# A change to a kernel

A Trainium2 kernel in raw Bass. Each change is traced through the code before it is run; then its result is given, and at the end why.

## The inputs

From the reference program:

~~~python
D_MODEL = 2048
BATCH = 1
SEQ = 256
DEPTH = 1
MLA_HEADS = 8
QK_NOPE = 128
QK_ROPE = 64
V_HEAD = 128
Q_LORA = 512
KV_LORA = 512
ROPE_THETA = 10000.0
Q_BLOCK = 128
GDN_HEADS = 8
GDN_DK = 128
GDN_DV = 128
CONV_WIDTH = 4
CHUNK = 64
GDN_QK = GDN_HEADS * GDN_DK
GDN_V = GDN_HEADS * GDN_DV
CONV_CH = 2 * GDN_QK + GDN_V
D_FF = ((8 * D_MODEL // 3 + 255) // 256) * 256
EPS = 1e-6
IN_SIZES = (Q_LORA, KV_LORA, QK_ROPE, GDN_QK, GDN_QK, GDN_V, GDN_V, GDN_HEADS, GDN_HEADS, 2 * D_MODEL)
IN_WIDTH = Q_LORA + KV_LORA + QK_ROPE + 2 * GDN_QK + 2 * GDN_V + 2 * GDN_HEADS + 2 * D_MODEL
GRID_W = 64
MIX_WIDTH = D_MODEL
CONV_WIDTH_2 = MIX_WIDTH // 2
NA_HEADS = 16
NA_HEAD_DIM = (MIX_WIDTH - CONV_WIDTH_2) // NA_HEADS
NA_WIDTH = NA_HEADS * NA_HEAD_DIM
CONV_KERNEL = 31
WIN_ROWS_MAX = 8
WIN_COLS = 16
D_FF_2 = 4 * D_MODEL
IN_COLS = 2 * CONV_WIDTH_2 + 3 * NA_WIDTH
RMS_EPS = 1e-6
LN_EPS = 1e-5
NEG_INF = -1e30
_drawn_inputs = setup_inputs
def setup_inputs(seed=0):
    out = dict(first_inputs(seed))
    for name, value in second_inputs(seed + 1).items():
        if name != "x":
            out[name + "_2"] = value
    return out
def setup_inputs(seed=0):
    import zlib
    import numpy as np
    out = dict(_drawn_inputs(seed))
    spreads = {}
    factors = {'b_ada': 4.874,
     'norm_mix': 8.0,
     'norm_ffn': 8.0,
     'q_a_norm': 8.0,
     'kv_a_norm': 8.0,
     'gdn_norm': 8.0,
     'b_dw_2': 4.215,
     'conv_ln_b_2': 7.949,
     'rpb_2': 8.0}
    for name, (base, spread) in spreads.items():
        noise = np.random.default_rng([zlib.crc32(name.encode()), seed]).standard_normal(out[name].shape)
        drawn = base * np.exp(spread * noise) if base else spread * noise
        out[name] = jnp.asarray(drawn.astype(out[name].dtype))
    for name, factor in factors.items():
        out[name] = (out[name] * factor).astype(out[name].dtype)
    return out
~~~

## The kernel

This version passes the check below. Parts that the changes do not touch are left out, as marked.

~~~python
import numpy as np
import concourse.bass as bass
from concourse import mybir
from contextlib import ExitStack
T = 256
NRAW, NEARLY, NHL = 5, 8, 3
LAG, EVLAG, AHEAD = 3, 4, 2
N_TILES = 6848
N_ADA = 192
LATE = [(2, 0), (2, 1), (3, 1), (4, 1), (3, 0), (4, 0), (5, 0), (5, 1)]
WOUT_ORDER = [8, 9, 10, 11, 12, 0, 1, 2, 3, 4, 5, 6, 7, 13, 14, 15]
GROUPS = 4
ROWS_AHEAD = 2
DIRECT = 16
HAND = 4
TAPS = (5, 10)
# ... lines 17 to 63 left out
    def wait_ge(self, *signals):
        for s in signals:
            if s is None:
                continue
            if isinstance(s, list):
                self.wait_ge(*s)
            elif s[1] > self.passed.get(s[0], 0):
                self.e.wait_ge(self.sem[s[0]], s[1])
                self.passed[s[0]] = s[1]
class Walk:
# ... lines 74 to 79 left out
    def do(self, step, sem, *a, n=1, **k):
        at = self.count.get(sem, 0)
        self.count[sem] = at + n
        if step in self.mine:
            self.mine[step](*a, **(dict(k, at=at) if n > 1 else k))
        return (sem, at + n)
    def load(self, step, sem, *a, **k):
        at = self.count.get(sem, 0)
# ... lines 88 to 93 left out
    def later(self, gen, lag=0, gap=LAG):
        self.pending.append([self.tile + lag, gen, gap])
# ... lines 96 to 113 left out
    def need(self, lst, i):
        while lst[i] is None:
            self.force()
        return lst[i]
# ... lines 118 to 121 left out
    def __init__(self, walk, items, free=None):
        self.walk, self.items = walk, items
        self.free = [free for _ in items]
        self.idle = list(range(len(items)))
    def get(self):
        while not self.idle:
            self.walk.force()
        i = self.idle.pop(0)
        return i, self.items[i], self.free[i]
    def release(self, i, *signals):
        self.free[i] = list(signals)
        assert i not in self.idle
        self.idle.append(i)
# ... lines 135 to 159 left out
def program(nc, xT, pos, cols_d, consts_d, wada, wst, bias_d, gain_d, out, log):
# ... lines 161 to 166 left out
    add, sub, mult = ALU.add, ALU.subtract, ALU.mult
    ctx = ExitStack()
    with ctx:
# ... lines 170 to 176 left out
        H2 = sb("H2", [128, 16, 512], f32r)
# ... lines 178 to 183 left out
        TV = sb("TV", [128, 4, 256])
        TE = sb("TE", [128, 3, 256])
        RS = sb("RS", [128, 3, 256])
        SQ = sb("SQ", [128, 2, 256])
        ADA = sb("ADA", [128, 1024])
        X = sb("X", [128, 16, 256])
        B1 = sb("B1", [128, 24, 256])
        B2 = sb("B2", [128, 24, 256])
        B3 = sb("B3", [128, 8, 256])
        BANK = [ctx.enter_context(nc.psum_tensor(f"BK{i}", [128, 512], f32)) for i in range(8)]
        S = {n: ctx.enter_context(nc.semaphore("s_" + n)) for n in SIGNALS + LOADS}
        def raw_at(slot):
            return RAW[:, slot, :] if slot < NRAW else EARLY[:, slot - NRAW, :]
        def col(name, j=0, w=1):
            return CO[:, COLS[name][0] + j:COLS[name][0] + j + w]
# ... lines 199 to 207 left out
        def m28(x):
            return x.rearrange("p (m h) -> p m h", m=2)
# ... lines 210 to 216 left out
        KPE, COS, SIN, F, Q = (B3[:, i, :] for i in (0, 2, 3, 4, 5))
        KPES = (B3[:, 0, :], B3[:, 1, :])
        BA, GS = B3[:, 4, :], B3[:, 5, :]
        def gs(o, w=16):
            return GS[:, o:o + w]
        BA_T, BETA, SPX, SPE, GG, GC, GL, BG, DK = (gs(0, 32), gs(32), gs(48), gs(64), gs(80), gs(96), gs(112), gs(128), gs(144))
# ... lines 223 to 229 left out
        CR = B2[:, 16:24, :].rearrange("p a t -> p (a t)")
        XSQ = B1[:, 0:16, :]
# ... lines 232 to 251 left out
        def sync(e):
# ... lines 253 to 265 left out
            def load_ada(slot, i, split):
                q.wait_ge(split)
                e.dma_start(raw_at(slot), wada[i]).then_inc(S[f"raw{slot}"], 16)
            def load_unit(slot, u, split):
                q.wait_ge(split)
# ... lines 271 to 274 left out
            def load_gain(free):
                q.wait_ge(free)
                e.dma_start(GAIN, gain_d.rearrange("(a n) -> a n", a=1).broadcast_to([128, 2048])).then_inc(S["gain"], 16)
# ... lines 278 to 283 left out
        def tensor(e):
# ... lines 285 to 322 left out
            def stat_add(bk, t, first, last, square, free):
                q.wait_ge(square, free)
                e.matmul(bk[:, 0:256], cn("ones"), t, start=first, stop=last).then_inc(S["st_p"], 1)
            def stat_sum(bk, tail, squares, free):
# ... lines 327 to 331 left out
                r.then_inc(S["st_p"], 1)
# ... lines 333 to 337 left out
            def acc2_sum(bk, squares, free):
                q.wait_ge(squares, free)
                e.matmul(bk[:, 0:256], cn("ones"), ACC2, start=True, stop=True).then_inc(S["st_p"], 1)
# ... lines 341 to 343 left out
            def kpe_swap(bk, ready, free):
                q.wait_ge(ready, free)
                e.matmul(bk[:, 0:256], cn("ident", -64, 64), KPE, start=True, stop=True).then_inc(S["ev_p"], 1)
# ... lines 347 to 355 left out
            def row_sum(bk, n, t, first, last, square, free):
                q.wait_ge(square, free)
# ... lines 358 to 408 left out
            def mla_scores(bk, qb, o, qn, kn, qp, qt, kt, pt, kpe, free):
                q.wait_ge(qt, kt, pt, kpe, free)
# ... lines 411 to 437 left out
            def conv_square_sum(bk, a, square, free):
                q.wait_ge(square, free)
# ... lines 440 to 447 left out
        def scalar(e):
            q = Engine(e, S)
            def c_sigmoid(cols):
                q.wait_ge(cols)
                e.activation(SC[:, 16:32], col("c", 0, 16), ACT.Sigmoid).then_inc(S["pre_a"], 1)
# ... lines 453 to 455 left out
            def modulated(j, mod, x):
                q.wait_ge(mod, x)
                e.activation(HF[j], X[:, j, :], ACT.Identity, bias=MOD[:, j:j + 1], scale=SC[:, 32 + j:33 + j]).then_inc(S["ev_a"], 1)
            def hi(u, slot, raw, used):
                q.wait_ge(raw, used)
                e.activation(HI[:, u % NHL, :], raw_at(slot), ACT.Copy).then_inc(S["hi"], 1)
            def copy_sum(dst, src, done, free):
                q.wait_ge(done, free)
                e.activation(dst, src, ACT.Copy).then_inc(S["ev_a"], 1)
            def split_hi(hi, src, bias, scale, ready, free):
                q.wait_ge(ready, free)
                if bias is not None:
                    e.activation(hi, src, ACT.Identity, bias=bias).then_inc(S["ev_a"], 1)
                else:
                    e.activation(hi, src, ACT.Copy, scale=1.0 if scale is None else scale).then_inc(S["ev_a"], 1)
            def tanh(dst, src, scale, ready, free=None):
                q.wait_ge(ready, free)
                e.activation(dst, src, ACT.Tanh, scale=scale).then_inc(S["ev_a"], 1)
            def sigmoid(dst, src, ready, free):
                q.wait_ge(ready, free)
                e.activation(dst, src, ACT.Sigmoid).then_inc(S["ev_a"], 1)
            def square(dst, src, ready, free):
                q.wait_ge(ready, free)
                e.activation(dst, src, ACT.Square).then_inc(S["st_a"], 1)
            def square_sum(c, src, ready):
                q.wait_ge(ready)
                e.activation(SQT[c], src, ACT.Square, accum_out=SUMT[:, c:c + 1]).then_inc(S["st_a"], 1)
            def gained(dst, src, scale, ready):
                q.wait_ge(ready)
                e.activation(dst, src, ACT.Copy, scale=scale).then_inc(S["ev_a"], 1)
            def root_table():
                e.preload_act_table_set("natural_log_exp_and_others")
            def root_guess(y, src, scale, eps, ready, at):
                q.wait_ge(ready)
                e.activation(y, src, ACT.Ln, scale=scale, bias=CO[0:y.shape[0], eps:eps + 1]).then_inc(S["st_a"], 1)
                q.wait_ge(("st_a", at + 1))
                e.activation(y, y, ACT.Exp, scale=-0.5).then_inc(S["st_a"], 1)
            def sine(dst, src, ready, before=None):
                q.wait_ge(ready, before)
# ... lines 495 to 501 stand in the diff
                e.activation(SPE, SPE, ACT.Exp, scale=-1.0).then_inc(S["l2_a"], 1)
                q.wait_ge(("l2_a", at + 1))
                e.activation(SPE, SPE, ACT.Ln, bias=1.0).then_inc(S["l2_a"], 1)
                e.activation(EA, col("A_log", 0, 8), ACT.Exp).then_inc(S["l2_a"], 1)
            def gate_exp(ready, at):
                q.wait_ge(ready)
                e.activation(DK, DK, ACT.Exp).then_inc(S["l2_a"], 1)
                e.activation(BG, GC, ACT.Exp).then_inc(S["l2_a"], 1)
            def row_square(t, src, ready, free):
                q.wait_ge(ready, free)
                e.activation(t, src, ACT.Square).then_inc(S["l2_a"], 1)
# ... lines 513 to 515 left out
            def padded(dst, bk, done, free, at):
                q.wait_ge(done, free)
                e.activation(dst[0:64, 0, :], bk[0:64, 0:256], ACT.Copy).then_inc(S["at_a"], 1)
                e.activation(dst[64:128, 1, :], bk[64:128, 0:256], ACT.Copy).then_inc(S["at_a"], 1)
            def soft_scale(p, c, share):
                q.wait_ge(share)
                e.activation(p, p, ACT.Copy, scale=SM[:, c + 2:c + 3]).then_inc(S["at_a"], 1)
            def tap_first(dst, src, o, ready, weights):
                q.wait_ge(ready, weights)
                e.activation(dst, src, ACT.Copy, scale=CO[:, o + 3:o + 4]).then_inc(S["ev_a"], 1)
            def conv_first(j, ready, free, weights):
                q.wait_ge(ready, free, weights)
                o = COLS["w_dw"][0] + 31 * j
                e.activation(CA[j], UP[:, j, 0:256], ACT.Identity, bias=col("b_dw", j), scale=CO[:, o:o + 1]).then_inc(S["cv_a"], 1)
            def turned_rows(dst, src, scale, done, free):
                q.wait_ge(done, free)
                for m in range(2):
                    r = e.activation(dst[:, m, :].rearrange("p (s n) -> p s n", s=3)[:, 0:3:2, :], m2h(src[:, 128 * m:128 * m + 128]), ACT.Copy, scale=scale[:, m:m + 1])
                r.then_inc(S["at_a"], 1)
            def turned(dst, src, done, free):
                q.wait_ge(done, free)
# ... lines 537 to 540 left out
            def g_copy(dst, src, done, free):
                q.wait_ge(done, free)
                e.activation(dst, src, ACT.Copy).then_inc(S["gd_a"], 1)
            def conv_square(a, ready):
                q.wait_ge(ready)
                e.activation(B1[:, a:a + 4, :], B1[:, 9 + a:13 + a, :], ACT.Square).then_inc(S["cv_a"], 1)
            def conv_affine(t, j, ready, free):
                q.wait_ge(ready, free)
                e.activation(t, CA[j], ACT.Identity, scale=col("ln_g", j), bias=col("ln_b", j)).then_inc(S["cv_a"], 1)
            def conv_tanh(y, t, ready, free):
                q.wait_ge(ready, free)
                e.activation(y, t, ACT.Tanh, scale=0.5).then_inc(S["cv_a"], 1)
# ... lines 553 to 555 left out
        def vector(e):
            q = Engine(e, S)
            def c_silu(ready, cols):
                q.wait_ge(ready, cols)
                e.tensor_tensor(SC[:, 0:16], SC[:, 16:32], col("c", 0, 16), mult).then_inc(S["pre_v"], 1)
            def halve(name, n, cols):
                q.wait_ge(cols)
                e.tensor_scalar(col(name, 0, n), col(name, 0, n), 0.5, None, mult).then_inc(S["pre_v"], 1)
            def norm_product(cols):
                q.wait_ge(cols)
                e.tensor_tensor(FP, col("final_norm", 0, 16), col("pre_mix", 0, 16), mult).then_inc(S["pre_v"], 1)
# ... lines 567 to 569 left out
            def unit_dot(slot, row, dst, start, raw, ready):
                q.wait_ge(raw, ready)
                e.tensor_tensor_reduce(raw_at(slot), raw_at(slot), row, 1.0, start, mult, add, dst).then_inc(S["ada"], 1)
            def x_scaled(j, norm, x):
                q.wait_ge(norm, x)
                e.tensor_tensor(X[:, j, :], X[:, j, :], RS[:, 0, :], mult).then_inc(S["ad_v"], 1)
            def mod_row(j, sums, cols):
                q.wait_ge(sums, cols)
                e.scalar_tensor_tensor(SC[:, 32 + j:33 + j], MOD[:, 16 + j:17 + j], 1.0, col("norm_mix", j), add, mult).then_inc(S["mod_v"], 1)
            def lo(u, slot, hi, used):
                q.wait_ge(hi, used)
                e.tensor_tensor(LO[:, u % NHL, :], raw_at(slot), HI[:, u % NHL, :].bitcast(f32), sub).then_inc(S["lo"], 1)
            def sum_halves(dst, bk, t, copied, free):
                q.wait_ge(copied, free)
                e.tensor_tensor(dst, bk[:, 0:256], t, add).then_inc(S["ev_v"], 1)
            def angle(pos_in, consts, at):
# ... lines 586 to 590 left out
                e.tensor_scalar(Q, F, float(1.0 / (2 * np.pi)), 12582912.0, mult, add).then_inc(S["pre_v"], 1)
                q.wait_ge(("pre_v", at + 3))
                e.tensor_scalar(Q, Q, 12582912.0, None, sub).then_inc(S["pre_v"], 1)
            def angle_turn(i, before):
                q.wait_ge(before)
                e.scalar_tensor_tensor(F, Q, -turns[i], F, mult, add).then_inc(S["pre_v"], 1)
# ... lines 597 to 599 left out
            def angle_cos(before, at):
# ... lines 601 to 603 left out
                e.tensor_scalar(Q, Q, -1.0, float(np.pi / 2), mult, add).then_inc(S["pre_v"], 1)
            def split_lo(lo, src, hi, bias, scale, ready):
                q.wait_ge(ready)
                if bias is not None:
                    e.scalar_tensor_tensor(lo, src, bias, hi.bitcast(f32), add, sub).then_inc(S["ev_v"], 1)
                elif scale is not None:
                    e.scalar_tensor_tensor(lo, src, scale, hi.bitcast(f32), mult, sub).then_inc(S["ev_v"], 1)
                else:
                    e.tensor_tensor(lo, src, hi.bitcast(f32), sub).then_inc(S["ev_v"], 1)
            def tensors(dst, a, b, op, ready, free=None):
                q.wait_ge(ready, free)
                e.tensor_tensor(dst, a, b, op).then_inc(S["ev_v"], 1)
            def scaled(dst, a, scalar, b, op0, op1, ready, free=None):
                q.wait_ge(ready, free)
                e.scalar_tensor_tensor(dst, a, scalar, b, op0, op1).then_inc(S["ev_v"], 1)
            def root_half(t, src, scale, eps, logged):
                q.wait_ge(logged)
                e.tensor_scalar(t, src, -0.5 * scale, -0.5 * eps, mult, add).then_inc(S["st_v"], 1)
            def root_out(y, t, half, guess, at):
                q.wait_ge(half, guess)
# ... lines 624 to 627 left out
                e.scalar_tensor_tensor(y, t, 1.5, y, add, mult).then_inc(S["st_v"], 1)
            def total(ready):
                q.wait_ge(ready)
                e.tensor_reduce(VT, SUMT.rearrange("p (m g) -> p m g", m=2), AX, add).then_inc(S["st_v"], 1)
            def stat_product(dst, a, b, ready):
                q.wait_ge(ready)
                e.tensor_tensor(dst, a, b, mult).then_inc(S["st_v"], 1)
            def gain(scale, normname, a, b, mod, cols, free):
                q.wait_ge(mod, cols, free)
                e.scalar_tensor_tensor(SC[:, 32 + a:32 + b], MOD[:, 16 * scale + a:16 * scale + b], 1.0, col(normname, a, b - a), add, mult).then_inc(S["ad_v"], 1)
# ... lines 638 to 643 stand in the diff
            def rope_cos(dst, src, turned, free):
                q.wait_ge(turned, free)
                e.tensor_tensor(dst, src, COS, mult).then_inc(S["ev_v"], 1)
            def rope_sin(dst, t, bk, turned, cos, free, at):
                q.wait_ge(turned, cos, free)
                e.tensor_tensor(t, bk[:, 0:256], SIN, mult).then_inc(S["ev_v"], 1)
                q.wait_ge(("ev_v", at + 1))
                e.tensor_tensor(dst, dst, t, add).then_inc(S["ev_v"], 1)
            def taps(dst, t, o, first, at):
                q.wait_ge(first)
                for s in (1, 2, 3):
                    q.wait_ge(("ev_v", at + s - 1) if s > 1 else None)
                    e.scalar_tensor_tensor(dst[:, s:256], t[:, 0:256 - s], CO[:, o + 3 - s:o + 4 - s], dst[:, s:256], mult, add).then_inc(S["ev_v"], 1)
            def ba_copy(bk, turned, free):
                q.wait_ge(turned, free)
                e.tensor_copy(BA_T.rearrange("p (m h) -> p m h", m=2), bk[:, 0:256].rearrange("p (m n) -> p m n", m=2)[:, :, 64:80]).then_inc(S["l2_v"], 1)
            def softplus_in(ready, at):
                q.wait_ge(ready)
                e.tensor_tensor(m28(SPX), BA_T.rearrange("p (m h) -> p m h", m=2)[:, :, 8:16], col("dt_bias", 0, 8).unsqueeze(1).broadcast_to([128, 2, 8]), add).then_inc(S["l2_v"], 1)
                q.wait_ge(("l2_v", at + 1))
                e.scalar_tensor_tensor(SPE, SPX, -1.0, SPX, mult, ALU.max).then_inc(S["l2_v"], 1)
            def decay_log(soft, at):
                q.wait_ge(soft)
                e.scalar_tensor_tensor(SPX, SPX, 0.0, SPE, ALU.max, add).then_inc(S["l2_v"], 1)
                q.wait_ge(("l2_v", at + 1))
                e.scalar_tensor_tensor(m28(GG), m28(SPX), -1.0, EA.unsqueeze(1).broadcast_to([128, 2, 8]), mult, mult).then_inc(S["l2_v"], 1)
            def cumulated(bk, summed, at):
                q.wait_ge(summed)
                e.tensor_copy(GC, bk[:, 0:16]).then_inc(S["l2_v"], 1)
# ... lines 673 to 680 stand in the diff
                e.scalar_tensor_tensor(B1[:, j, :], B1[:, j, :], scale, bk[:, 256 * i:256 * i + 256], mult, mult).then_inc(S["l2_v"], 1)
            def mla_mask(p, ps, qb, scores, free):
                q.wait_ge(scores, free)
                e.scalar_tensor_tensor(p, ps, 192.0 ** -0.5, cn("mm", 128 - 128 * qb, 256), mult, add).then_inc(S["at_v"], 1)
            def na_mask(p, ps, i, scores, bias, free):
                q.wait_ge(scores, bias, free)
                e.scalar_tensor_tensor(p, ps, RQ[:, i % 2:i % 2 + 1], BB[i % 4], mult, add).then_inc(S["at_v"], 1)
# ... lines 688 to 700 left out
            def soft_share(c, grown):
                q.wait_ge(grown)
# ... lines 703 to 714 left out
            def g_lower(grown):
                q.wait_ge(grown)
# ... lines 717 to 728 left out
            def g_less(dst, bk, done, more=None):
                q.wait_ge(done, more)
# ... lines 731 to 734 left out
            def g_queries(hg, tt, grown, q_in, free):
                q.wait_ge(grown, q_in, free)
                e.tensor_tensor(h4(QG), B1[:, 4 * hg:4 * hg + 4, tt], h4(EG), mult).then_inc(S["gd_v"], 1)
            def g_carry(bk, r0, state, out_done, at):
                q.wait_ge(state, out_done)
                for h in range(4):
                    e.scalar_tensor_tensor(hx(SS, h), hx(SS, h), EG[:, 128 * h + r0 + 63:128 * h + r0 + 64], bk[:, 128 * h:128 * h + 128], mult, add).then_inc(S["gd_v"], 1)
# ... lines 742 to 744 left out
            def conv_tap(j, i, before):
                q.wait_ge(before)
                o = COLS["w_dw"][0] + 31 * j
                e.scalar_tensor_tensor(CA[j], UP[:, j, i:i + 256], CO[:, o + i:o + i + 1], CA[j], mult, add).then_inc(S["cv_v"], 1)
            def conv_mean(bk, summed, free):
                q.wait_ge(summed, free)
                e.tensor_scalar(MEAN, bk[:, 0:256], 1.0 / 1024, None, mult).then_inc(S["cv_v"], 1)
            def conv_rows(a, b, op, ready):
                q.wait_ge(ready)
                e.tensor_tensor(B1[:, 9 + a:13 + a, :], B1[:, 9 + a:13 + a, :], b.unsqueeze(1).broadcast_to([128, 4, 256]), op).then_inc(S["cv_v"], 1)
            def conv_silu(t, y, grown):
                q.wait_ge(grown)
                e.scalar_tensor_tensor(t, y, 1.0, t, add, mult).then_inc(S["cv_v"], 1)
# ... lines 758 to 764 stand in the diff
                      g_level0=g_level0, g_level=g_level, g_less=g_less, g_rows=g_rows, g_queries=g_queries, g_carry=g_carry,
                      pad_zero=pad_zero, conv_tap=conv_tap, conv_mean=conv_mean, conv_rows=conv_rows, conv_silu=conv_silu))
        def gpsimd(e):
            q = Engine(e, S)
            def square_add(p, square, free):
                q.wait_ge(square, free)
                e.tensor_tensor(SQ[:, 0, :], SQ[:, 0, :], B3[:, 6 + p, :], add).then_inc(S["st_g"], 1)
            def scaled_square(j, x, free, before, at):
                q.wait_ge(x, free)
                sq = SQ[:, 1, :]
                e.tensor_scalar(sq, X[:, j, :], col("final_norm", j), None, mult).then_inc(S["st_g"], 1)
                q.wait_ge(("st_g", at + 1), before)
                e.tensor_tensor(ACC2 if j == 0 else sq, sq, sq, mult).then_inc(S["st_g"], 1)
                if j:
                    q.wait_ge(("st_g", at + 2))
                    e.tensor_tensor(ACC2, ACC2, sq, add).then_inc(S["st_g"], 1)
            def bias_mask(i, loaded):
                q.wait_ge(loaded)
                e.tensor_tensor(BB[i % 4], BB[i % 4], cn("nm"), add).then_inc(S["at_g"], 1)
            def part_add(dst, t, copied):
                q.wait_ge(copied)
                e.tensor_tensor(dst, dst, t, add).then_inc(S["ev_g"], 1)
            walk(dict(part_add=part_add, square_add=square_add, scaled_square=scaled_square, bias_mask=bias_mask))
        def walk(mine, log=None):
            w = Walk(mine)
            do, load, later, need, now = w.do, w.load, w.later, w.need, w.now
# ... lines 791 to 793 left out
            tv = Ring(w, [TV[:, i, :] for i in range(4)])
# ... lines 795 to 808 left out
            raw_free, raw_by = [None] * (NRAW + NEARLY), [-1] * (NRAW + NEARLY)
# ... lines 810 to 875 left out
            def feed(u):
# ... lines 877 to 879 left out
                while st["proc"] <= lin_at[u]:
# ... lines 881 to 884 left out
            def blocks(H, toks, k0, wname, kbase, outs, order=None, wide=False):
                ks = list(order or range(len(toks)))
                banks = []
                for g in range(len(outs)):
                    ring = lbank if g < 3 and (lbank.idle or len(mbank.idle) < 3) else mbank
                    bi, bk, fr = ring.get()
                    banks.append(((ring, bi), bk, fr))
                for c, k in enumerate(ks):
                    for g, (n, evac) in enumerate(outs):
# ... lines 894 to 896 left out
                        if log is not None:
                            log.append((wname, kbase + k, n))
# ... lines 899 to 901 left out
                        tok = do("tile", "tile", u, i, bk, H, k0 + k, wide, c % 2 == 1, c == 0, last, lo_tok[u], need(toks, k), fr if c == 0 else None)
                        if last:
                            later(evac(bk, tok, own), EVLAG)
                        if i == 7:
                            unit_pe[u] = tok
                            feed(u + AHEAD)
                            w.flush()
                            yield
                        elif i % 2 == 1:
                            w.flush()
                if i != 7:
# ... lines 913 to 920 stand in the diff
                i, t, fr = te.get()
                a = do("copy_sum", "ev_a", t, bk[:, 256:512], tok, fr)
                yield
                v = do("sum_halves", "ev_v", dst, bk, t, a, free)
                te.release(i, v)
                own[0].release(own[1], v)
# ... lines 927 to 931 left out
            def split(dst, j, src, tok, free=None, bias=None, scale=None):
                hi, lo = dst[:, j, 0:256], dst[:, j, 256:512]
                a = do("split_hi", "ev_a", hi, src, bias, scale, tok, free)
                yield
                return do("split_lo", "ev_v", lo, src, hi, bias, scale, a)
            def rsqrt_steps(y, t, src, scale, eps, *ready, loaded=False):
                if not loaded:
                    do("root_table", "st_a", n=0)
                a = do("root_guess", "st_a", y, src, scale, COLS["eps"][0] + (eps > 5e-6), list(ready), n=2)
                yield
                h = do("root_half", "st_v", t, src, scale, eps, (a[0], a[1] - 1))
                yield
                return do("root_out", "st_v", y, t, h, a, n=3)
# ... lines 945 to 947 left out
            class Stats:
                def __init__(self, *waits):
                    self.before = self.body = list(waits)
                    self.first = True
                    self.done = None
                    self.tail = None
                    self.n = 0
                def square(self, src, tok, final=False):
                    if final:
                        self.body = self.before
                        self.tail = self.sq = do("square", "st_a", SQ[:, 1, :], src, tok, self.before)
                        self.before = self.before + [self.tail]
                        return self.tail
                    if self.first:
                        k = self.sq = do("square", "st_a", SQ[:, 0, :], src, tok, self.before)
                        self.first = False
                        self.taken = [self.before, self.before]
                    else:
                        p = self.n % 2
                        self.n += 1
                        k = self.sq = do("square", "st_a", B3[:, 6 + p, :], src, tok, self.taken[p])
                        k = do("square_add", "st_g", p, k, self.before)
                        self.taken[p] = [k]
                    self.before = [k]
                    return k
                def finish_steps(self, n, eps, *waits, y=None):
                    do("root_table", "st_a", n=0)
                    yield
                    bi, bk, fr = mbank.get()
                    m = do("stat_sum", "st_p", bk, self.tail, self.before if self.tail is None else self.body, fr)
                    self.done = m
                    yield
                    v = yield from rsqrt_steps(RS[:, 0, :] if y is None else y, RS[:, 1, :], bk[:, 0:256], 1.0 / n, eps, m, *waits, loaded=True)
                    mbank.release(bi, v)
                    return v
                def finish(self, *a, **k):
                    return whole(self.finish_steps(*a, **k))
# ... lines 985 to 994 left out
            rs_tok, h_tok = [None], [None] * 16
# ... lines 996 to 1012 left out
            for i in range(4):
                a = do("square", "st_a", XSQ[:, 4 * i:4 * i + 4, :], X[:, 4 * i:4 * i + 4, :], tk_x[i], None)
                for j in range(4 * i, 4 * i + 4):
                    x_stat = do("stat_add", "st_p", xbk, XSQ[:, j, :], j == 0, j == 15, [a, tk_consts], xfr)
# ... lines 1017 to 1019 left out
            def row_unit(j, i):
# ... lines 1021 to 1024 left out
                half = CR[:, 1024 * h:1024 * h + 1024]
# ... lines 1026 to 1050 left out
            def rotary():
# ... lines 1052 to 1061 left out
                a1 = do("sine", "pre_a", SIN, F, k)
# ... lines 1063 to 1065 left out
            CBLK = [*range(8), 8]
            Q03 = [9 + j for h in range(4) for j in (8 + h, h, 16 + h)]
            Q47 = [9 + j for h in range(4, 8) for j in (8 + h, h, 16 + h)]
            FIRST = (CBLK + Q03 + Q47)[:DIRECT]
# ... lines 1070 to 1074 left out
                def release(self, half, *signals):
                    self.used.append(list(signals))
                    if len(self.used) == 2:
                        self.ring.release(self.i, *self.used)
# ... lines 1079 to 1085 left out
            def direct_row(r):
                for g in range(DIRECT // 8):
                    s = lin_at[w.tile // 8]
                    slot = slot_of(s)
                    for i in range(8):
# ... lines 1091 to 1093 left out
                        if log is not None:
                            log.append(("w_in", r, FIRST[b]))
                        done_tok[b] = do("direct", "tile", slot, i, bk, 256 * (b % 2), r, r == 15, raw(s), need(hf_tok, r), fr if r == 0 else None)
                    raw_free[slot] = done_tok[b]
                    assert st["proc"] == s
                    st["proc"] += 1
                    while load_next():
                        pass
                    w.flush()
            for r in range(16):
# ... lines 1104 to 1106 left out
                while hf_tok[r] is None:
                    next(row_done[0], None)
                direct_row(r)
            while row_done:
# ... lines 1111 to 1114 left out
            p1_end = [("tile", w.tile), h_tok[15], r_last, half_tok[0]]
            feed(w.tile // 8 + 2)
            need(tk_rest, 0)
            tk_cos = need(rot_tok, 0)
            x_used = hf_tok[15]
            CQ = [X[:, i, :] for i in range(8)]
            RN = {"kpe": None}
            def rope(dst, src, tok):
                yield
                bi, bk, fr = mbank.get()
                m = do("rope_turn", "ev_p", bk, src, [tok, tk_rest[0]], fr)
                i, t, fr2 = tv.get()
                v2 = do("rope_cos", "ev_v", dst, src, m, None)
                yield
                v = do("rope_sin", "ev_v", dst, t, bk, m, tk_cos, [fr2, v2], n=2)
                mbank.release(bi, v)
# ... lines 1131 to 1164 stand in the diff
                m = do("kpe_swap", "ev_p", b2, k, fr)
                yield
                RN["kpe"] = do("copy_sum", "ev_a", KPES[1], b2[:, 0:256], m, tk_cos)
                mbank.release(bi, RN["kpe"])
# ... lines 1169 to 1180 stand in the diff
                def first(j):
# ... lines 1182 to 1187 stand in the diff
                        yield
                    i, t, a = ahead or first(j)
                    v = do("taps", "ev_v", t, B1[:, j, :], COLS["conv_w"][0] + 4 * j, a, n=3)
                    s1 = do("tanh", "ev_a", B1[:, j, :], t, 1.0, v)
                    ahead = first(js[c + 1]) if c < 11 and raw_tok[js[c + 1]] is not None else None
                    yield
                    qkv_tok[j] = do("scaled", "ev_v", B1[:, j, :], B1[:, j, :], 1.0, t, add, mult, s1)
                    tv.release(i, qkv_tok[j])
                    yield
                if ns is Q03:
                    later(qkv_chain(Q47), 0, TAPS[1])
            def scalars():
                bi, bk, fr = mbank.get()
                m = do("ba_turn", "l2_p", bk, need(lin_tok, "ba"), fr)
# ... lines 1202 to 1210 stand in the diff
                bi, bk2, fr = mbank.get()
                m = do("cumulate", "l2_p", bk2, [g_tok, tk_rest[0]], fr)
                yield
                k = do("cumulated", "l2_v", bk2, m, n=3)
# ... lines 1215 to 1222 stand in the diff
                order = [(b + 4 * hg + i, n + i) for i in range(4) for b, n in ((8, 4), (0, 0))]
                while None in [qkv_tok[j] for j, n in order]:
                    yield
                bi, bk, fr = mbank.get()
                for c, (j, n) in enumerate(order):
                    i, t, ft = te.get()
                    a = do("row_square", "l2_a", t, B1[:, j, :], qkv_tok[j], ft)
# ... lines 1230 to 1233 left out
                need(H2_tok, 7)
                while rs_busy[0]:
                    yield
                rs_busy[0] = True
                r = yield from rsqrt_steps(RS[:, 0, :], RS[:, 1, :], bk[:, 0:256], 1.0, 1e-6, m, H2_tok[7], rs_used[0])
                mbank.release(bi, r)
                yield
                for n in range(0, 8, 2):
# ... lines 1242 to 1245 left out
                    for i in range(2):
                        j = (0 if n < 4 else 8) + 4 * hg + n % 4 + i
                        qkv_tok[j] = do("unit_rows", "l2_v", bk, j, i, 128.0 ** -0.5 if n < 4 else 1.0, m)
# ... lines 1249 to 1256 left out
            def gdn():
                while lin_tok["sc"] is None or H2_tok[7] is None:
                    yield
                sc_tok = lin_tok["sc"]
                cq_used = [H2_tok[7], tk_cos, *p1_end]
                before = {n: cq_used for n in ("KBG", "KDEC", "VB", "AT", "LT", "CT", "MM", "MT", "SS", "DD", "EG", "QG", "UU")}
                for hg in range(2):
# ... lines 1264 to 1267 left out
                    for mt in range(2):
# ... lines 1269 to 1364 left out
                        for cc in range(2):
# ... lines 1366 to 1379 left out
                            oe = do("g_copy", "gd_a", B1[:, 4 * hg:4 * hg + 4, ts], bk5[:, 0:256].rearrange("p (h n) -> p h n", h=4), mo, R["qg"])
                            mbank.release(b5, oe)
                            s_tok = g("g_carry", bk4, r0, ms, mo, n=4)
                            mbank.release(b4, s_tok)
                            yield
                        for n in ("MM", "QG", "AT", "UU", "KDEC"):
                            before[n] = [mo, wm]
                        before["EG"] = before["SS"] = [s_tok, mo, R["qg"]]
                    for h in hs:
                        o_tok[h] = oe
# ... lines 1390 to 1408 stand in the diff
            kn_r = Ring(w, [B2[:, 2, :], B2[:, 3, :]], c_used)
            qp_r = Ring(w, [B2[:, 4, :], B2[:, 5, :]], c_used)
            vt_r = Ring(w, [B2[:, 6 + i, :].rearrange("p (m n) -> p m n", m=2) for i in range(3)], c_used)
            mst = {}
            av = {}
            mo_tok = [None] * 8
            HD = {}
            def softmax_stages(scores, biasmask, keys, pv, pr, ptr):
# ... lines 1417 to 1423 left out
                def s1(i):
# ... lines 1425 to 1427 left out
                    mst[i].append(do("soft_exp", "at_a", p, c, v))
# ... lines 1429 to 1611 left out
            def gate_a(j):
                run(block(H1, h_tok, 0, "w_in", 0, 42 + j, ev_gate(YA, ga_tok, j, mla_free), wide=True))
                run(block(H2, mo_tok, 8, "w_o_mla", 0, j, ev_ya(j)))
            def gate_b(j):
                run(block(H1, h_tok, 0, "w_in", 0, 58 + j, ev_gate(GB, gb_tok, j, up_free), wide=True))
# ... lines 1617 to 1619 left out
            later(l2norm(1), 0, 6)
            for j in range(16):
                gate_b(j)
            need(mo_tok, 7)
# ... lines 1624 to 1626 left out
            need(hg_done, 0)
            for j in range(8):
                run(block(H1, h_tok, 0, "w_in", 0, 33 + j, ev_z(j), wide=True))
# ... lines 1630 to 1632 left out
            need(hg_done, 1)
            x_free = now()
            def reload():
                for i in range(4):
                    x2_tok[0] = load("load_x2", "xr", i, x_free)
                yield
            x2_tok = [None]
            later(reload(), 24)
            m_tok = [None] * 16
            def ev_yb(j):
                def f(bk, tok, own):
                    i, t, fr = tv.get()
                    v = do("scaled", "ev_v", t, GB[j], 1.0, bk[:, 0:256], add, mult, tok, [fr, need(gb_tok, j)])
                    own[0].release(own[1], v)
                    yield
                    v = do("tensors", "ev_v", t, t, YA[j], add, v, need(ya_tok, j))
                    yield
                    m_tok[j] = yield from split(H1, j, t, v, h1_free, scale=0.5)
                    tv.release(i, m_tok[j])
                return f
            run(blocks(H2, gdn_tok, 8, "w_o_gdn", 0, [(j, ev_yb(j)) for j in range(5)]))
# ... lines 1654 to 1660 stand in the diff
                        more = [extra, need(mod_tok, 2 * gate + j // 8), x_tok[j]]
                        scalar = MOD[:, 16 * gate + j:16 * gate + j + 1]
                        if wide:
                            i, t, fr = tv.get()
                            k = yield from raw_sum(t, bk, tok, own, fr)
                            yield
                            x_tok[j] = do("scaled", "ev_v", X[:, j, :], t, scalar, X[:, j, :], mult, add, k, more)
                            tv.release(i, x_tok[j])
                        else:
                            x_tok[j] = do("scaled", "ev_v", X[:, j, :], bk[:, 0:256], scalar, X[:, j, :], mult, add, tok, more)
                            own[0].release(own[1], x_tok[j])
                            yield
                        if ST is not None:
                            ST.square(X[:, j, :], x_tok[j], final=(j == 15 and gate == 2))
                    return f
                return mk
            ev = ev_res(2, ST, need(x2_tok, 0), False)
# ... lines 1678 to 1683 left out
            rs_tok = ST.finish(2048, 1e-6)
            spin(12)
            Sp = ST
            h_tok = [None] * 16
            later(adaln(3, 4, "norm_ffn", [need(mod_tok, i) for i in (6, 7, 8, 9)], rs_tok, x_tok, h_tok, range(16), mid), 0, 1)
            def ffn(cuts, up, first, down_name, ev_down, wide_down):
                at = 0
                for ci, n in enumerate(cuts):
# ... lines 1692 to 1698 left out
                    for j in range(16):
                        run(block(H2, f_tok, 0, down_name, at, j, ev_down(ci, j), wide=wide_down(ci, j)))
# ... lines 1701 to 1735 left out
            ST = Stats(Sp.done)
# ... lines 1737 to 1855 left out
            SY = Stats()
# ... lines 1857 to 1956 left out
            later(drain())
# ... lines 1958 to 1960 left out
            ST = SY
# ... lines 1962 to 1994 left out
            h_tok = [None] * 16
# ... lines 1996 to 2041 left out
            ST = Stats()
# ... lines 2043 to 2137 left out
def kernel(**inp):
# ... lines 2139 to 2141 left out
    I = {k: np.asarray(v) for k, v in inp.items()}
# ... lines 2143 to 2145 left out
    kpe = w_in[:, 1024:1088]
    ba = w_in[:, 5184:5200]
# ... lines 2148 to 2208 left out
~~~

## The check

Each version is built for the chip and then run in the instruction-level simulator with its race detector on. The run must end, and the outputs must be finite and agree with the reference within bounds. A version can fail by a data race, a semaphore race, a deadlock, NaN or inf, wrong values, a read of memory that it has not written, or a refusal by the build. The simulator fills memory that was never written with NaN and refuses most reads of bytes that still belong to an earlier tile.

## Change 1, to the kernel above

~~~diff
--- before.py
+++ after.py
@@ -495,7 +495,7 @@
                 e.activation(dst, src, ACT.Sin).then_inc(S["pre_a"], 1)
             def beta(ready):
                 q.wait_ge(ready)
-                e.activation(m28(BETA), BA_T.rearrange("p (m h) -> p m h", m=2)[:, :, 0:8], ACT.Sigmoid).then_inc(S["l2_a"], 1)
+                e.activation(m28(BETA), BA_T.rearrange("p (m h) -> p m h", m=2)[:, :, 0:8], ACT.Tanh, scale=0.5).then_inc(S["l2_a"], 1)
             def softplus(ready, at):
                 e.preload_act_table_set("natural_log_exp_and_others")
                 q.wait_ge(ready)
@@ -638,6 +638,9 @@
             def normed(t, j, gained, norm, x, free):
                 q.wait_ge(gained, norm, x, free)
                 e.scalar_tensor_tensor(t, X[:, j, :], SC[:, 32 + j:33 + j], RS[:, 0, :], mult, mult).then_inc(S["ad_v"], 1)
+            def copy_half(dst, src, done, free):
+                q.wait_ge(done, free)
+                e.tensor_copy(dst, src).then_inc(S["ev_v"], 1)
             def rope_half(turned):
                 q.wait_ge(turned)
                 e.memset(KPE[64:128, :], 0.0).then_inc(S["ev_v"], 1)
@@ -673,8 +676,10 @@
                 e.tensor_copy(GL, bk[:, 16:32]).then_inc(S["l2_v"], 1)
                 q.wait_ge(("l2_v", at + 2))
                 e.tensor_tensor(DK, GL, GC, sub).then_inc(S["l2_v"], 1)
-            def beta_gate(grown, beta):
+            def beta_gate(grown, beta, at):
                 q.wait_ge(grown, beta)
+                e.tensor_scalar(BETA, BETA, 0.5, 0.5, mult, add).then_inc(S["l2_v"], 1)
+                q.wait_ge(("l2_v", at + 1))
                 e.tensor_tensor(BG, BG, BETA, mult).then_inc(S["l2_v"], 1)
             def unit_rows(bk, j, i, scale, spread):
                 q.wait_ge(spread)
@@ -758,7 +763,7 @@
             walk(dict(c_silu=c_silu, halve=halve, norm_product=norm_product, lo=lo, c_row=c_row, unit_dot=unit_dot, x_scaled=x_scaled, mod_row=mod_row, sum_halves=sum_halves,
                       angle=angle, angle_turn=angle_turn, angle_clip=angle_clip, angle_cos=angle_cos,
                       split_lo=split_lo, tensors=tensors, scaled=scaled, root_half=root_half, root_out=root_out,
-                      stat_product=stat_product, total=total, gain=gain, normed=normed, rope_cos=rope_cos, rope_half=rope_half, rope_sin=rope_sin, taps=taps,
+                      stat_product=stat_product, total=total, gain=gain, normed=normed, rope_cos=rope_cos, rope_half=rope_half, copy_half=copy_half, rope_sin=rope_sin, taps=taps,
                       ba_copy=ba_copy, softplus_in=softplus_in, decay_log=decay_log, cumulated=cumulated, beta_gate=beta_gate,
                       unit_rows=unit_rows, mla_mask=mla_mask, norm_column=norm_column, query_zero=query_zero, value_zero=value_zero, na_mask=na_mask, soft_max=soft_max, soft_share=soft_share,
                       g_zero=g_zero, g_columns=g_columns, g_decay=g_decay, g_lower=g_lower, g_product=g_product,
@@ -913,8 +918,11 @@
                     yield
             def block(H, toks, k0, wname, kbase, n, evac, order=None, wide=False):
                 return blocks(H, toks, k0, wname, kbase, [(n, evac)], order, wide)
-            def copy_out(dst, bk, tok, own, free=None):
-                a = do("copy_sum", "ev_a", dst, bk[:, 0:256], tok, free)
+            def copy_out(dst, bk, tok, own, free=None, by_v=False):
+                if by_v:
+                    a = do("copy_half", "ev_v", dst, bk[:, 0:256], tok, free)
+                else:
+                    a = do("copy_sum", "ev_a", dst, bk[:, 0:256], tok, free)
                 own[0].release(own[1], a)
                 return a
             def raw_sum(dst, bk, tok, own, free=None):
@@ -1131,34 +1139,48 @@
                 tv.release(i, v)
                 return v
             cq_tok = [None] * 8
-            SQS = [Stats(x_stat), None]
+            c_stat = [None, None]
+            roots = []
+            CSQ = [SQ[:, 0, :], SQ[:, 1, :], B3[:, 6, :], B3[:, 7, :]]
             def ev_c(j):
                 def f(bk, tok, own):
-                    cq_tok[j] = copy_out(CQ[j], bk, tok, own, x_used)
-                    yield
-                    while j > 3 and SQS[0].done is None:
-                        yield
-                    if j == 4:
-                        SQS[1] = Stats(*SQS[0].before, SQS[0].done)
-                    SQS[j // 4].square(CQ[j], cq_tok[j])
-                    if j % 4 == 3:
-                        yield
-                        yield from cnorm(j // 4)
+                    cq_tok[j] = copy_out(CQ[j], bk, tok, own, x_used, by_v=j // 2 % 2 == 1)
+                    yield
                 return f
             H2_tok = [None] * 16
-            def cnorm(half):
-                k = yield from SQS[half].finish_steps(512, 1e-6, *([h_tok[15]] if half == 0 else [need(H2_tok, 3)]))
-                name = "q_a_norm" if half == 0 else "kv_a_norm"
-                for j in range(4):
+            def cnorms():
+                do("root_table", "st_a", n=0)
+                used = [x_stat] * 4
+                c_bk = []
+                for half in range(2):
+                    while None in cq_tok[4 * half:4 * half + 4]:
+                        yield
+                    bi, bk, fr = mbank.get()
+                    for j in range(4):
+                        a = do("square", "st_a", CSQ[j], CQ[4 * half + j], cq_tok[4 * half + j], used[j])
+                        used[j] = c_stat[half] = do("stat_add", "st_p", bk, CSQ[j], j == 0, j == 3, a, fr if j == 0 else None)
+                    c_bk.append((bi, bk))
+                    yield
+                for half in range(2):
+                    bi, bk = c_bk[half]
+                    r = yield from rsqrt_steps(RS[:, 2 * half, :], SQ[:, 1, :] if half else RS[:, 1, :], bk[:, 0:256], 1.0 / 512, 1e-6, c_stat[half], h_tok[15], loaded=True)
+                    mbank.release(bi, r)
+                    roots.append(r)
+                later(crows(), 2, 3)
+            def crows():
+                for j in range(8):
+                    half = j // 4
                     i, t, fr = tv.get()
-                    c = do("scaled", "ev_v", t, CQ[4 * half + j], col(name, j), RS[:, 0, :], mult, mult, k, fr)
-                    yield
-                    H2_tok[4 * half + j] = yield from split(H2, 4 * half + j, t, c, raw_free[NRAW:])
-                    tv.release(i, H2_tok[4 * half + j])
+                    c = do("scaled", "ev_v", t, CQ[j], col("kv_a_norm" if half else "q_a_norm", j % 4), RS[:, 2 * half, :], mult, mult, roots[half], fr)
+                    yield
+                    H2_tok[j] = yield from split(H2, j, t, c, raw_free[NRAW:])
+                    tv.release(i, H2_tok[j])
             def ev_kpe(bk, tok, own):
-                k = lin_tok["ba"] = copy_out(BA, bk, tok, own, tk_cos)
-                yield
-                k = yield from rope(KPE, BA, k)
+                lin_tok["ba"] = copy_out(BA, bk, tok, own, tk_cos)
+                yield
+                later(key_rope(), 40, 6)
+            def key_rope():
+                k = yield from rope(KPE, BA, lin_tok["ba"])
                 k = do("rope_half", "ev_v", k)
                 yield
                 bi, b2, fr = mbank.get()
@@ -1169,12 +1191,12 @@
             qkv_tok = [None] * 24
             lin_tok = {"ba": None}
             raw_tok = [None] * 24
-            def ev_qkv(j, wide):
+            def ev_qkv(j, wide, by_v=False):
                 def f(bk, tok, own):
                     if wide:
                         raw_tok[j] = yield from raw_sum(B1[:, j, :], bk, tok, own, x_stat)
                     else:
-                        raw_tok[j] = copy_out(B1[:, j, :], bk, tok, own, x_stat)
+                        raw_tok[j] = copy_out(B1[:, j, :], bk, tok, own, x_stat, by_v=by_v)
                         yield
                 return f
             def qkv_chain(ns):
@@ -1182,6 +1204,8 @@
                     i, t, fr = tv.get()
                     return i, t, do("tap_first", "ev_a", t, B1[:, j, :], COLS["conv_w"][0] + 4 * j, [raw_tok[j], fr], cw_tok)
                 js = [n - 9 for n in ns]
+                while lin_tok["soft"] is None:
+                    yield
                 ahead = None
                 for c, j in enumerate(js):
                     while raw_tok[j] is None:
@@ -1202,9 +1226,11 @@
                 yield
                 k = do("ba_copy", "l2_v", bk, m, tk_cos)
                 mbank.release(bi, k)
+                k2 = do("softplus_in", "l2_v", k, n=2)
+                while len(roots) < 2:
+                    yield
+                a2 = lin_tok["soft"] = do("softplus", "l2_a", k2, n=3)
                 a1 = do("beta", "l2_a", k)
-                k2 = do("softplus_in", "l2_v", k, n=2)
-                a2 = do("softplus", "l2_a", k2, n=3)
                 yield
                 g_tok = do("decay_log", "l2_v", a2, n=2)
                 yield
@@ -1215,8 +1241,8 @@
                 mbank.release(bi, k)
                 a = do("gate_exp", "l2_a", k, n=2)
                 yield
-                lin_tok["sc"] = do("beta_gate", "l2_v", a, a1)
-            lin_tok["sc"] = None
+                lin_tok["sc"] = do("beta_gate", "l2_v", a, a1, n=2)
+            lin_tok["sc"] = lin_tok["soft"] = None
             l2_tok = [None, None]
             rs_used, rs_busy = [None], [False]
             def l2norm(hg):
@@ -1390,19 +1416,20 @@
                     hg_done[hg] = [s_tok, mo, oe]
                     later(onorm(hg))
             def ev_first(n):
-                return ev_c(n) if n < 8 else ev_kpe if n == 8 else ev_qkv(n - 9, False)
+                return ev_c(n) if n < 8 else ev_kpe if n == 8 else ev_qkv(n - 9, False, FIRST.index(n) // 2 % 2 == 1)
             for b, n in enumerate(FIRST):
                 own, bk, _ = held[b // 2]
                 later(ev_first(n)(bk[:, 256 * (b % 2):256 * (b % 2) + 256], done_tok[b | 1], (own, b % 2)))
-            later(scalars(), 16, 14)
+            later(cnorms(), 1, 1)
+            later(scalars(), 2, 10)
             later(l2norm(0), 64, 6)
-            later(qkv_chain(Q03), 20, TAPS[0])
+            later(qkv_chain(Q03), 12, TAPS[0])
             later(gdn(), 96, HAND)
             for n in REST:
                 run(block(H1, h_tok, 0, "w_in", 0, n, ev_qkv(n - 9, True), wide=True))
-            while None in (cq_tok[7], RN["kpe"], lin_tok["ba"]):
+            while None in (H2_tok[7], RN["kpe"], lin_tok["ba"]):
                 w.force()
-            c_used = [cq_tok[7], RN["kpe"], lin_tok["ba"], *p1_end]
+            c_used = [H2_tok[7], RN["kpe"], lin_tok["ba"], *p1_end]
             pr = Ring(w, [B2[:, 11 + i, :] for i in range(4)], c_used)
             ptr = Ring(w, [B2[:, 9, :], B2[:, 10, :]], c_used)
             qn_r = Ring(w, [B2[:, 0, :], B2[:, 1, :]], c_used)
@@ -1654,7 +1681,7 @@
             for j in range(5, 16):
                 run(block(H2, gdn_tok, 8, "w_o_gdn", 0, j, ev_yb(j)))
             x_tok = [None] * 16
-            ST = Stats(SQS[1].done, *x_free)
+            ST = Stats(c_stat[1], *x_free)
             def ev_res(gate, ST, extra, wide):
                 def mk(j):
                     def f(bk, tok, own):
~~~

### Trace

**Step 1. The hunks in order.**
- `beta`: `ACT.Sigmoid` becomes `ACT.Tanh, scale=0.5`, into BETA (in B3[:,5]), signal l2_a.
- `copy_half`: new VectorE copy of PSUM into SBUF, signal ev_v.
- `beta_gate`: a `tensor_scalar` on BETA is added, so it counts 2 on l2_v and takes `at`.
- The vector walk dictionary gains `copy_half`.
- `copy_out`: `by_v` chooses the engine.
- `ev_c`, `cnorm`, `SQS`: replaced by `cnorms` and `crows`, using SQ, B3[:,6..7], RS[:,0..2] and two mbank banks.
- `ev_kpe`: the rope part moves to `key_rope`, lag 40.
- `ev_qkv` gains `by_v`; `qkv_chain` waits for `lin_tok["soft"]`.
- `scalars`: softplus is issued after both roots and before beta.
- Scheduling lags change; `c_used` takes H2_tok[7]; the later `Stats` takes `c_stat[1]`.

**Step 2. Beta arithmetic and counts.** sigmoid(x) equals 0.5·tanh(x/2)+0.5. `e.tensor_scalar(BETA, BETA, 0.5, 0.5, mult, add)` supplies exactly that. Does BG read the corrected BETA? `q.wait_ge(("l2_v", at + 1))` separates the two vector instructions. `Walk.do` passes `at` when n > 1, and the call has `n=2`, so the signature `beta_gate(grown, beta, at)` fits. With count c before, the increments reach c+1 and c+2, and `lin_tok["sc"]` is c+2. `gdn` starts only when `lin_tok["sc"]` is set. BETA's writer on ACT is covered by `a1`, and `a`, the later l2_a value of gate_exp, is above it. The two agree.

**Step 3. Which engine empties which bank.** Two blocks share a bank: `held[b // 2]`, columns `256 * (b % 2)`. Could ACT and VectorE read one bank together, which the Trainium skill's PSUM page lists as a collision even for read against read? For C blocks `by_v=j // 2 % 2 == 1`: 0,1 ACT; 2,3 VectorE; 4,5 ACT; 6,7 VectorE. Block b=8 is `ev_kpe`, with the default ACT. Its neighbour b=9 has index 9, 9//2=4, even, so ACT. Indices 10,11 VectorE; 12,13 ACT; 14,15 VectorE. No bank is split between engines. PE writes are over because each reader waits `done_tok[b | 1]`, the second block's last token. The bank is handed on only when `len(self.used) == 2`, with both signals.

**Step 4. Legality and consumers of `copy_half`.** PSUM to SBUF in fp32 on VectorE, one PSUM input: allowed. Destinations are X[:,2], X[:,3], X[:,6], X[:,7] and B1 rows j=0,16,17,10 (Q03 runs 8,0,16,9,1,17,10). Are earlier accesses of X finished? `x_used = hf_tok[15]`; `modulated` reads X on ACT, waits for `x_scaled` and signals ev_a in order. The assignment of hf_tok is left out, so that much rests on its name. For B1, `x_stat` is the last PE read of XSQ. Readers: `tap_first` waits `raw_tok[j]`, now an ev_v token, and `taps` waits on `tap_first`. `square` waits `cq_tok`. These orders are explicit.

**Step 5. `cnorms` squares and sums.** Half 0: j=0..3 write SQ0, SQ1, B3[6], B3[7], each waiting `x_stat`, the wait that the former Stats object began with. PE adds with start at j=0 and stop at j=3 in one fp32 bank. Half 1: square j waits `used[j]`, the stat_add that read that buffer in half 0. Do the two groups clear each other's written bits? They do not: half 1 takes a second `mbank.get()` while the first is still held. The ones matrix is loaded, since the x statistic used it earlier on PE behind `tk_consts`.

**Step 6. The roots.** Half 0: y=RS0, t=RS1. Half 1: y=RS2, t=SQ1. Is SQ1 still being read by PE when VectorE's `root_half` writes it? `root_guess` waits `c_stat[1]`, the last stat_add of half 1, and `root_half` waits its Ln. PE completes matmuls in program order, so the j=1 read is over. `root_half` reads the bank after Ln has finished; the concurrent Exp touches only y in SBUF. RS0's readers in the first phase are behind `h_tok[15]`. RS2 has no earlier users; the same h_tok[15] wait stands there.

**Step 7. `crows`.** It starts only after both entries of `roots` exist, so no None token slips through `wait_ge`. Trip j=0 reads CQ0 and RS0 with roots[0]; j=3 is the same with column 3; j=4 uses RS2, `kv_a_norm` column 0; j=7 column 3. The cq copies are ordered by copy → square → stat_add → Ln → root_out. H2_tok[7] is last on VectorE, hence `l2norm`, which rewrites RS0 behind `H2_tok[7]`, and `cq_used` in gdn are both safe. The H2 write still waits `raw_free[NRAW:]`.

**Step 8. Later reuse of SQ and B3[6..7].** `ST = Stats(c_stat[1], *x_free)` begins with the last PE read of all four squares. SQ1's later vector use as scratch is covered by `x_free = now()`. Nothing printed writes these buffers between.

**Step 9. `key_rope`, delayed.** Could BA be overwritten first? BA is B3[:,4]; its printed writers are the rotary work (F) before `tk_cos` and `ev_kpe`. `lin_tok["ba"]` is set before `later(key_rope(), 40, 6)`. MLA buffers wait for `RN["kpe"]`, and the build loop forces until it is not None.

**Step 10. Can the waits circle?** In the walk each token used already has its step issued, so the engine queues follow one global order. In Python: `qkv_chain` needs soft, soft needs two roots, the roots need cq_tok and two mbanks, and those come from the ev_first generators alone. `scalars` releases its bank before `while len(roots) < 2`. `l2norm` may hold a bank while `need(H2_tok, 7)` forces, but `crows` takes only a tv slot. tv holders: chain 2, crows 1, rope 1, which is four of four. The body of `force` is left out, but no tv holder waits on another holder.

**Step 11. Activation tables.** `root_table` now precedes the squares, and beta's Tanh follows the logarithm set, with Exp in `gate_exp` behind it. The ScalarE page says that a pass normally puts a load before each activation that needs one, so a missing set would cost time, not values.

**Step 12. Weighing.** No printed line gives a fault. The riskiest new access is VectorE emptying direct-phase banks beside ACT; the pairing by `// 2 % 2` together with `done_tok[b | 1]` closes it. Next is SQ1 as root scratch, closed by `c_stat[1]`. What is left is the hidden use of X near hf_tok[15]. The forecast is that the version will pass.

Verdict before the run: it passes the check (chance of passing: 82 in 100).

### Result

The version passed the check. It also gave the right result on a Trainium2 chip.

## Why change 1 passed

A near version failed with a data race:

~~~text
RaceCondition: Single-core race (core 0)
WRITE(RS) without proper synchronization with prior op READ(RS) which is DVE instruction #214, but this WRITE is only synchronized with DVE instructions through #213.
Prior Instruction I-7071 : DVE TensorScalarPtr wait:S[s_st_v]>=7 out=[dt.float32@RS_set:[[768, 128], [1, 256]]] in=[dt.float32@RS_set+256:[[768, 128], [1, 256]], 1.5, dt.float32@RS_set:[[768, 128], [1, 256]]] op0=AluOpType.add reverse0=False op1=AluOpType.mult reverse1=False apply_transpose=False is_tensor_scalar_addr=False is_scalar_tensor_tensor=True is_tensor_tensor_scan=False negate_second_output=False  update:S[s_st_v]++1
[cut]
~~~

From that version to this one:

~~~diff
--- before.py
+++ after.py
@@ -1164,5 +1164,5 @@
                 for half in range(2):
                     bi, bk = c_bk[half]
-                    r = yield from rsqrt_steps(RS[:, 2 * half, :], RS[:, 1, :], bk[:, 0:256], 1.0 / 512, 1e-6, c_stat[half], h_tok[15], loaded=True)
+                    r = yield from rsqrt_steps(RS[:, 2 * half, :], SQ[:, 1, :] if half else RS[:, 1, :], bk[:, 0:256], 1.0 / 512, 1e-6, c_stat[half], h_tok[15], loaded=True)
                     mbank.release(bi, r)
                     roots.append(r)
~~~

The likeliest place to break is the second root in `cnorms`. Its `root_half` runs on VectorE and waits only for the Ln, `(a[0], a[1] - 1)`. That Ln waits for `c_stat[1]` and `h_tok[15]`, and neither says that the first root's `root_out` is complete.

The near version gave both roots `RS[:, 1, :]` as scratch. Its message names as prior read I-7071, whose operands `RS_set+256`, 1.5 and `RS_set` match `e.scalar_tensor_tensor(y, t, 1.5, y, add, mult)` with t = RS[:, 1, :]. The writing instruction is cut; it is likely the second `root_half`, synchronized with DVE only through #213.

The passing line uses `SQ[:, 1, :] if half else RS[:, 1, :]`. SQ[:, 1, :] was last read by the PE in `stat_add`. `c_stat[1]` covers that read, and the Ln carries the wait to VectorE.

The removed code had reused the same rows safely: `cnorm(1)` passed `need(H2_tok, 3)` to the root, and that token lies behind the first root's `scaled`.

The deciding rule, that a write after a read on VectorE also needs a wait or an explicit drain, comes from the message; the DVE page measures only stale read-after-write. Whether the near version would harm a chip: not run.

The trace in hindsight. The forecast was right. Step 6 decided it: it followed SQ[:, 1, :] from the PE read through `c_stat[1]` and the Ln to `root_half`. It did not ask why RS[:, 1, :] could not serve twice, the hazard the near version met.

Step 8, "Nothing printed writes these buffers between", is false: the second `root_half` writes SQ[:, 1, :], as the step's own previous sentence implies. Step 10, "come from the ev_first generators alone", is false for the banks: `rope`, `scalars` and `cnorms` also call `mbank.release`.

Steps 4, 8 and 10 rested partly on left-out lines: `hf_tok`, `now` and `force`. The pass settles those doubts for the checker; the chip result was right too.

To carry over. When two root computations that ran one after the other are issued without the wait between them, check every scratch row they share, including one that a single engine both reads and rewrites.
